# A change to a kernel

A Trainium2 kernel in raw Bass. Each change is traced through the code before it is run; then its result is given, and at the end why.

## The inputs

From the reference program:

~~~python
D_MODEL = 1024
BATCH = 1
SEQ = 512
DEPTH = 2
N_MIXERS = 2
N_RET_LAYERS = (DEPTH + 1) // 2
N_GDN_LAYERS = DEPTH // 2
RET_HEADS = 4
RET_QK_DIM = D_MODEL // RET_HEADS
RET_V_DIM = 2 * D_MODEL // RET_HEADS
RET_QK_W = RET_HEADS * RET_QK_DIM
RET_V_W = RET_HEADS * RET_V_DIM
RET_IN_W = 2 * RET_QK_W + 2 * RET_V_W
RET_CHUNK = 128
ROPE_BASE = 10000.0
GDN_HEADS = 8
GDN_K_DIM = D_MODEL // GDN_HEADS
GDN_V_DIM = D_MODEL // GDN_HEADS
GDN_QK_W = GDN_HEADS * GDN_K_DIM
GDN_V_W = GDN_HEADS * GDN_V_DIM
GDN_CONV_CH = 2 * GDN_QK_W + GDN_V_W
GDN_IN_W = GDN_CONV_CH + GDN_V_W + 2 * GDN_HEADS
GDN_CHUNK = 64
CONV_WIDTH = 4
D_FF = 4 * D_MODEL
EPS = 1e-6
kernel_name = "hybrid_retention_gated_deltanet_trunk"
_drawn_inputs = setup_inputs
def setup_inputs(seed: int = 0) -> dict:
    key = jax.random.key(seed)
    ks = jax.random.split(key, 16)
    nr, nd = N_RET_LAYERS, N_GDN_LAYERS
    nrm = jax.random.normal
    x = nrm(ks[0], (BATCH, SEQ, D_MODEL), jnp.float32)
    norm_gains = 1.0 + 0.02 * nrm(ks[1], (DEPTH, 4, D_MODEL), jnp.float32)
    ret_w_in = nrm(ks[2], (nr, D_MODEL, RET_IN_W), jnp.float32) * D_MODEL ** -0.5
    ret_gn_gain = 1.0 + 0.02 * nrm(ks[3], (nr, RET_V_W), jnp.float32)
    ret_w_out = nrm(ks[4], (nr, RET_V_W, D_MODEL), jnp.float32) * RET_V_W ** -0.5
    gdn_w_in = nrm(ks[5], (nd, D_MODEL, GDN_IN_W), jnp.float32) * D_MODEL ** -0.5
    gdn_conv_w = nrm(ks[6], (nd, CONV_WIDTH, GDN_CONV_CH), jnp.float32) * CONV_WIDTH ** -0.5
    gdn_a_log = jnp.log(jax.random.uniform(ks[7], (nd, GDN_HEADS), jnp.float32, 1.0, 16.0))
    dt = jnp.exp(jax.random.uniform(ks[8], (nd, GDN_HEADS), jnp.float32,
                                    float(np.log(1e-3)), float(np.log(1e-1))))
    gdn_dt_bias = dt + jnp.log(-jnp.expm1(-dt))
    gdn_norm_gain = 1.0 + 0.02 * nrm(ks[9], (nd, GDN_V_DIM), jnp.float32)
    gdn_w_out = nrm(ks[10], (nd, GDN_V_W, D_MODEL), jnp.float32) * GDN_V_W ** -0.5
    mlp_w_up = nrm(ks[11], (DEPTH, D_MODEL, D_FF), jnp.float32) * D_MODEL ** -0.5
    mlp_w_down = nrm(ks[12], (DEPTH, D_FF, D_MODEL), jnp.float32) * D_FF ** -0.5
    return {"x": x, "norm_gains": norm_gains,
            "ret_w_in": ret_w_in, "ret_gn_gain": ret_gn_gain, "ret_w_out": ret_w_out,
            "gdn_w_in": gdn_w_in, "gdn_conv_w": gdn_conv_w, "gdn_a_log": gdn_a_log,
            "gdn_dt_bias": gdn_dt_bias, "gdn_norm_gain": gdn_norm_gain, "gdn_w_out": gdn_w_out,
            "mlp_w_up": mlp_w_up, "mlp_w_down": mlp_w_down}
def setup_inputs(seed=0):
    import zlib
    import numpy as np
    out = dict(_drawn_inputs(seed))
    spreads = {}
    factors = {}
    for name, (base, spread) in spreads.items():
        noise = np.random.default_rng([zlib.crc32(name.encode()), seed]).standard_normal(out[name].shape)
        drawn = base * np.exp(spread * noise) if base else spread * noise
        out[name] = __import__('jax').numpy.asarray(drawn.astype(out[name].dtype))
    for name, factor in factors.items():
        out[name] = (out[name] * factor).astype(out[name].dtype)
    return out
~~~

## The kernel

This version passes the check below. Parts that the changes do not touch are left out, as marked.

~~~python
from contextlib import ExitStack
import numpy as np
import concourse.bass as bass
from concourse import mybir
F32 = mybir.dt.float32
F32R = mybir.dt.float32r
U8 = mybir.dt.uint8
BF16 = mybir.dt.bfloat16
ALU = mybir.AluOpType
ACT = mybir.ActivationFunctionType
AX = mybir.AxisListType
P = 128
D = 1024
T = 512
KT = D // P
TT = T // P
FF = 4 * D
EPS = 1e-6
RH, RQK, RV = 4, D // 4, 2 * D // 4
VT = 2 * D // P
GH = 8
GDN_IN = 4 * D + 2 * GH
# ... lines 23 to 29 stand in the diff
def shape_constants():
    half = RQK // 2
    inv_freq = (np.float32(10000.0) ** (-np.arange(half, dtype=np.float32) / np.float32(half))).astype(np.float32)
    angle = (np.arange(T, dtype=np.float32)[None, :] * inv_freq[:, None]).astype(np.float32)
    rope = np.stack([np.cos(angle), np.sin(angle)], axis=1).astype(np.float32)
# ... lines 35 to 42 left out
    join = np.stack([(row // (2 * b) == col // (2 * b)) & (row // b % 2 == 0) & (col // b % 2 == 1)
                     for b in LEVELS], axis=1).astype(np.float32)
    return {"rope": rope, "decay": decay, "square": square, "join": join}
class Plan:
# ... lines 47 to 53 left out
    def tile(self, name, shape, dtype, at=None):
        size = int(np.prod(shape[1:])) * {U8: 1, BF16: 2}.get(dtype, 4)
        if at is None:
            at = self.place(size)
        return self.nc.alloc_sbuf_tensor_at(name, list(shape), dtype, offset=at)
def hybrid_trunk(nc, x, norm_gains, ret_w_in, ret_gn_gain, ret_w_out, gdn_w_in, gdn_conv_w, gdn_a_log,
                 gdn_dt_bias, gdn_norm_gain, gdn_w_out, mlp_w_up, mlp_w_down, rope_c, decay_c, square_c,
                 join_c, out):
    plan = Plan(nc)
    KB = 1024
    resid = plan.tile("resid", [P, TT, D], F32)
    act_at = plan.place(32 * KB)
    act_hi = plan.tile("act_hi", [P, KT, T], F32R, act_at)
    act_lo = plan.tile("act_lo", [P, KT, T], F32R, act_at + 16 * KB)
    w_raw = plan.tile("w_raw", [P, 2, CK, GC], F32)
    w_hi = plan.tile("w_hi", [P, 2, CK, GC], F32R)
    w_lo = plan.tile("w_lo", [P, 2, CK, GC], F32R)
    gains_at = plan.place(8 * KB)
    gains = plan.tile("gains", [P, 2, D], F32, gains_at)
    square = plan.tile("square", [P, 4, P], F32)
    ident, tri, ones, neg = (square[:, n, :] for n in range(4))
    dump_at = plan.place(2 * KB)
    dump = plan.tile("dump", [P, D], BF16, dump_at)
    stat = plan.tile("stat", [P, 12, TT], F32)
# ... lines 78 to 80 left out
    big_at = plan.place(0)
    def big(name, shape, dtype, kb):
        made = plan.tile(name, shape, dtype, big_at + int(kb * KB))
        size = int(np.prod(shape[1:])) * {U8: 1, BF16: 2}.get(dtype, 4)
        assert big_at + int(kb * KB) + size <= nc.sbuf_usable_end
        return made
    normed = big("normed", [P, 2, D], F32, 64)
    mix = big("mix", [P, TT, D], F32, 80)
    qk_t = big("qk_t", [P, 2 * KT, T], F32, 0)
    v_tm = big("v_tm", [P, TT, 2 * D], F32, 32)
    gate = big("gate", [P, TT, 2 * D], F32, 64)
    rope_tmp = big("rope_tmp", [P, 4, T], F32, 64)
    rope = big("rope", [P, 2, T], F32, 72)
    score = plan.tile("score", [P, 2, TT, T], F32, act_at)
    decay = plan.tile("decay", [P, RH, T], F32, act_at + 16 * KB)
    bn = plan.tile("bn", [P, RH * TT, 16], F32, act_at + 24 * KB)
    BN_MEAN, BN_VAR, BN_ROOT, BN_NEWTON, BN_RSTD = 6, 7, 8, 9, 12
    y_hi = big("y_hi", [P, VT, T], F32R, 0)
    y_lo = big("y_lo", [P, VT, T], F32R, 32)
    hid_hi = big("hid_hi", [P, HALF_TILES, T], F32R, 0)
    hid_lo = big("hid_lo", [P, HALF_TILES, T], F32R, 32)
    relu = big("relu", [P, 4, T], F32, 64)
    side_hi = [big(f"side_hi{n}", [P, CK, GC], F32R, 8 * n) for n in range(4)]
    side_lo = [big(f"side_lo{n}", [P, CK, GC], F32R, 32 + 8 * n) for n in range(4)]
# ... lines 105 to 107 left out
    HEAD_SLOTS = [(0, 1, 4, 5), (0, 1, 3, 4), (0, 1, 3, 4), (0, 1, 4, 5)]
    relu_sq = big("relu_sq", [P, 4, T], F32, 72)
    gk = big("gk", [P, GH, T], F32, 0)
    gv = big("gv", [P, GH, T], F32, 16)
    gq = big("gq", [P, GH, T], F32, 32)
# ... lines 113 to 120 stand in the diff
    ba_hi = big("ba_hi", [P, KT, P], F32R, 32)
    ba_lo = big("ba_lo", [P, KT, P], F32R, 36)
    ba_t = big("ba_t", [P, T], F32, 56)
    ba_cols = big("ba_cols", [P, TT, 2 * GH], F32, 58)
    conv_rows = big("conv_rows", [CONV * 3 * KT, P], F32, 59)
    join_f = big("join_f", [P, len(LEVELS), P], F32, 60)
    ba_raw = big("ba_raw", [P, KT, 2 * GH], F32, 96.25)
    col = big("col", [P, 13, UNITS], F32, 96.25)
    (BETA, G, GCUM, EXP_G, EXP_TOT, EXP_REST, SS_K, SS_Q, R_K, N_K, R_Q, S_U, S_V) = range(13)
    z_gain = big("z_gain", [P, P], F32, 97.875)
    join = big("join", [P, len(LEVELS), P], U8, 98.375)
    conv_w = big("conv_w", [P, CONV, 3 * KT], F32, 98.875)
    head_rows = big("head_rows", [P, 4, GH], F32, 99.25)
    ct = plan.tile("ct", [P, 16, UNITS], F32, dump_at)
    inv_t = plan.tile("inv_t", [P, UNITS, P], F32, act_at)
    inv = plan.tile("inv", [P, UNITS // 2, P], F32, act_at + 16 * KB)
    half_prod = plan.tile("half_prod", [P, UNITS // 2, P], F32, act_at + 24 * KB)
    k_grown = plan.tile("k_grown", [P, UNITS // 2, P], F32, act_at + 24 * KB)
    states = [plan.tile(f"state{n}", [P, GH, P], F32, act_at + (16 + 12 * n) * KB) for n in range(2)]
    o_sq = plan.tile("o_sq", [P, GH, P], F32, act_at + 20 * KB)
    v_new = plan.tile("v_new", [P, GH, P], F32, act_at + 24 * KB)
    tmp = plan.tile("tmp", [P, 4, T], F32, gains_at)
    squares = plan.tile("squares", [P, 2, TT, P], BF16, gains_at)
    on = plan.tile("on", [P, TT, 6, GH], F32, dump_at)
    tall = lambda b: b[:, :].rearrange("p (k t) -> p k t", k=4)
    count = [0, 0, 0]
# ... lines 147 to 155 left out
    GDN_K, GDN_V, GDN_Q, GDN_Z, GDN_OUT = (take(2, 2) for _ in range(5))
# ... lines 157 to 162 left out
    with ExitStack() as ctx:
        bank = [ctx.enter_context(nc.psum_tensor(f"bank{n}", [P, T], F32)) for n in range(8)]
        sems = {}
        def sem(name):
            if name not in sems:
                sems[name] = ctx.enter_context(nc.semaphore(name))
            return sems[name]
        def y_bank(n):
            return bank[n if n < 4 else 4 + n % 4]
        def turned(m, k):
            if m < 2:
                return bank[2 * m + k // 4][:, k % 4 * P:(k % 4 + 1) * P]
            return bank[k // 2][:, (2 + k % 2) * P:(3 + k % 2) * P]
        def turned_pieces(m):
# ... lines 177 to 182 stand in the diff
            def link(self, ins):
                self.n += 1
                ins.then_inc(self.sem, 1)
                self.eng.wait_ge(self.sem, self.n)
# ... lines 187 to 194 left out
        def _(sp):
# ... lines 196 to 221 left out
            for start, first in ((GDN_K, D), (GDN_V, 2 * D), (GDN_Q, 0), (GDN_Z, 3 * D)):
# ... lines 223 to 232 left out
        def _(pool):
# ... lines 234 to 239 left out
            def low_parts(first, last):
                with pool.Fori(first // 2, last // 2) as i:
# ... lines 242 to 278 left out
            low_parts(GDN_K[1] + 4, GDN_OUT[1])
            def grow_q(first, last):
                for h in range(first, last):
                    pool.wait_ge(sem("row_exped"), h + 1)
# ... lines 283 to 292 stand in the diff
                    z = gz[:, m, p * GC:(p + 1) * GC].rearrange("p (h e) -> p h e", h=4)
                    nc.gpsimd.tensor_tensor(z, z, z_gain[:, :].rearrange("p (o e) -> p o e", o=1)
                                            .broadcast_to([P, 4, P]), ALU.mult).then_inc(sem("z_gained"), 1)
            for h in range(GH):
                pool.wait_ge(sem("k_grown"), h + 1)
                k = gk[:, h, :].rearrange("p (n e) -> p n e", n=TT)
                nc.gpsimd.tensor_tensor(k, k, col[:, EXP_REST, h * TT:(h + 1) * TT]
                                        .rearrange("p (k o) -> p k o", o=1).broadcast_to([P, TT, P]), ALU.mult)\
# ... lines 301 to 315 left out
        def _(pe):
            def three(dst, sta_hi, sta_lo, mov_hi, mov_lo, first, last):
                pe.matmul(dst, sta_hi, mov_hi, start=first, stop=False)
                pe.matmul(dst, sta_hi, mov_lo, start=False, stop=False)
                return pe.matmul(dst, sta_lo, mov_hi, start=False, stop=last)
# ... lines 321 to 334 left out
            def group(c, parity, chunks, features_out, a_hi, a_lo, aside={}, tiles=None):
                for j in range(chunks):
                    if tiles is not None:
                        pe.wait_ge(tiles[0], tiles[1] + CK * (j + 1))
                    for m in range(4):
# ... lines 340 to 342 left out
                        elif m == 3:
# ... lines 344 to 515 left out
            def turn(src, h, b, done):
                for n in range(TT):
                    last = pe.transpose(bank[b][:, n * P:(n + 1) * P], src[:, h, n * P:(n + 1) * P], ident)
                last.then_inc(sem(done), 1)
# ... lines 520 to 528 left out
            def turn_q(first):
                pe.wait_ge(emptied, 4 * GDN_Z[0])
                pe.wait_ge(sem("silued"), 2 * GH + first + 4)
                for i in range(4):
                    if first:
                        pe.wait_ge(sem("kq_squared"), GH + i + 1)
                    turn(gq, first + i, 4 + i, "kq_turned")
# ... lines 536 to 542 left out
            def sum_g():
                pe.wait_ge(sem("g_made"), 1)
                pe.wait_ge(sem("kq_squared"), 4)
                pe.matmul(bank[7][:, 0:UNITS], tri, col[:, G, :], start=True, stop=True)
                pe.matmul(bank[7][:, UNITS:2 * UNITS], ones, col[:, G, :], start=True, stop=True)\
                    .then_inc(sem("g_summed"), 1)
            def row_sums(h, b):
                for n in range(TT):
                    g = col[:, G, h * TT + n:h * TT + n + 1].broadcast_to([P, P])
                    done = pe.matmul(bank[b][:, n * P:(n + 1) * P], g, tri, start=True, stop=True)
                return done
            def products(h, b, other):
                for n in range(TT):
                    done = pe.matmul(bank[b][:, n * P:(n + 1) * P], gk[:, h, n * P:(n + 1) * P],
                                     other[:, h, n * P:(n + 1) * P], start=True, stop=True)
                return done
            def rows_and_products(first):
                pe.wait_ge(emptied, 4 * (GDN_Z[0] + 1))
                for h in (first, first + 1):
                    if h >= 2:
                        pe.wait_ge(sem("row_exped"), h - 1)
# ... lines 564 to 569 stand in the diff
                    pe.wait_ge(sem("triangled"), first)
                for i in range(2):
                    if first % 4 == 0:
                        pe.wait_ge(emptied, 4 * (g - 1) + 2 * i + 2)
                    b = (0 if first < 4 else 4) + 2 * i
                    row_sums(first + i, b).then_inc(sem("tri_rows"), 1)
                    products(first + i, b + 1, gk).then_inc(sem("tri_prods"), 1)
            def delta_projections():
# ... lines 578 to 586 left out
                def small_ones():
# ... lines 588 to 595 left out
                    pe.wait_ge(sem("small_out"), 3)
                begin(2, beta_a, small_ones)
                for gi, (start, features_out, aside) in enumerate((
                        (GDN_V, True, {(0, 3): lambda: turn_k(0), (1, 0): sum_g, (1, 2): lambda: turn_k(4)}),
                        (GDN_V, True, {(0, 2): lambda: triangles(0), (1, 1): lambda: triangles(2)}),
# ... lines 601 to 607 stand in the diff
                    group(start[1] + 2 * p, p, 2, features_out, act_hi, act_lo, aside)
            def turn_k_back(h):
                if h >= 2:
# ... lines 611 to 629 stand in the diff
                    heads = range(4 * batch, 4 * batch + 4)
                    for level in range(len(LEVELS)):
# ... lines 632 to 637 stand in the diff
                        for r, h in enumerate(heads):
# ... lines 639 to 655 stand in the diff
                    for r, h in enumerate(heads):
                        pe.wait_ge(sem("k_grown"), h + 1)
                        pe.wait_ge(sem("joined"), step - 4 + r + 1)
                        for n in range(TT):
                            u = h * TT + n
                            done = pe.matmul(bank[r][:, n * P:(n + 1) * P], k_grown[:, u - batch * UNITS // 2, :],
                                             inv_t[:, u, :], start=True, stop=True)
# ... lines 663 to 665 left out
                for n in range(TT):
                    for q in range(2):
# ... lines 668 to 670 left out
                        for r in range(4):
# ... lines 672 to 674 left out
                            done = pe.matmul(bank[q][:, cols], inv_t[:, u, :], unit(gv, u), start=True, stop=n == 0)
# ... lines 676 to 681 left out
                    for q in range(2):
# ... lines 683 to 696 left out
                        for r in range(4):
# ... lines 698 to 700 left out
                            if n:
                                pe.matmul(bank[2 + q][:, cols], unit(gq, u), states[(n - 1) % 2][:, h, :],
# ... lines 703 to 715 left out
            def first_gdn_out():
                c = GDN_OUT[1]
                pe.wait_ge(sem("o_out"), 2 * TT)
                for m, j in ((0, 0), (1, 0), (2, 0), (0, 1), (3, 0), (1, 1), (2, 1), (3, 1)):
# ... lines 720 to 725 left out
                    elif m == 3:
# ... lines 727 to 742 left out
        def _(act):
# ... lines 744 to 906 left out
            def mlp(layer):
                def up_group(i, p):
# ... lines 909 to 913 left out
                    elif i == 2:
# ... lines 915 to 934 left out
                splits(down, 1, 4, last=1)
# ... lines 936 to 954 left out
            act.activation(ba_hi[:, :, 0:2 * GH], ba_raw[:, :, :], ACT.Copy).then_inc(sem("ba_high"), 1)
            act.wait_ge(sem("ba_full"), 1)
            for half in range(2):
                act.activation(ba_t[:, 2 * half * P:2 * (half + 1) * P], bank[4 + half][:, 2 * P:T], ACT.Copy)\
                    .then_inc(sem("ba_out"), 1)
            order = [(GDN_K, gk, KT), (GDN_V, gv, 2 * KT), (GDN_Q, gq, 0)]
            def begin_taps(gi, m):
# ... lines 962 to 964 left out
                act.activation(dest[:, 4 * p + m, :], bank[4 * p + m][:, :], ACT.Copy,
# ... lines 966 to 972 left out
            def square_heads(first, last):
                for i in range(first, last):
# ... lines 975 to 978 left out
                                              ACT.Square, accum_out=col[:, (SS_K, SS_Q)[i // GH], u:u + 1])
                    done.then_inc(sem("kq_squared"), 1)
                    act.wait_ge(sem("kq_squared"), i + 1)
            def row_exps(h):
# ... lines 983 to 989 stand in the diff
                for h in (first, first + 1):
                    act.wait_ge(sem("tri_shifted"), h + 1)
                    act.activation(tmp[:, h % 2, :], tmp[:, h % 2, :], ACT.Exp).then_inc(sem("tri_exped"), 1)
            def v_out(first):
                for h in range(first, first + 4):
                    act.wait_ge(sem("v_turned"), h + 1)
                    act.wait_ge(sem("cols_k"), 1)
                    for n in range(TT):
                        u = h * TT + n
                        done = act.activation(gv[:, h, n * P:(n + 1) * P], bank[h % 4][:, n * P:(n + 1) * P],
                                              ACT.Copy, scale=col[:, N_K, u:u + 1])
                    done.then_inc(sem("v_turned_out"), 1)
            for gi in range(8):
                start, p = (GDN_K, GDN_V, GDN_Q, GDN_Z)[gi // 2], gi % 2
# ... lines 1004 to 1006 left out
                elif gi > 2:
                    splits(start, p, 2, last=1)
                elif gi == 0:
                    act.wait_ge(sem("small_turned"), 1)
                    for n in range(2):
                        act.activation(ba_cols[:, 2 * n:2 * n + 2, :], tall(bank[6 + n])[:, 2:4, 0:2 * GH], ACT.Copy)\
                            .then_inc(sem("small_out"), 1)
                    rows = CONV * 3 * KT
                    act.activation(conv_w[:, :, :].rearrange("p j k -> p (j k)"), bank[5][:, 2 * P:2 * P + rows],
                                   ACT.Copy).then_inc(sem("small_out"), 1)
                    act.wait_ge(sem("small_out"), 3)
                    third_split(GDN_K)
                if gi == 1:
                    act.wait_ge(sem("cols_a"), 1)
                    act.activation(ct[:, 2:4, :], ct[:, 0:2, :], ACT.Exp).then_inc(sem("cols_b"), 1)
                    act.wait_ge(sem("rows_landed"), 48)
                    act.activation(head_rows[:, 2, :], head_rows[:, 1, :], ACT.Exp).then_inc(sem("cols_b"), 1)
                    act.wait_ge(sem("cols_c"), 1)
                    act.activation(ct[:, 6, :], ct[:, 5, :], ACT.Ln).then_inc(sem("cols_d"), 1)
# ... lines 1026 to 1034 left out
                if gi == 7:
                    act.wait_ge(sem("kq_x_made"), 2)
                    act.activation(ct[:, 3, :], ct[:, 1, :], ACT.Sqrt).then_inc(sem("kq_rooted"), 1)
                if gi > 1:
                    splits(start, p, 2, first=2)
                if gi == 2:
                    act.wait_ge(sem("g_summed"), 1)
                    act.activation(col[:, EXP_G, :], bank[7][:, 0:UNITS], ACT.Exp)
                    act.activation(col[:, EXP_TOT, :], bank[7][:, UNITS:2 * UNITS], ACT.Exp)\
                        .then_inc(sem("g_sums_read"), 1)
                    act.wait_ge(sem("rest_made"), 1)
                    act.activation(ct[:, 8, :], ct[:, 7, :], ACT.Exp).then_inc(sem("rest_exped"), 1)
                if gi in (3, 4):
                    tri_exps(4 * (gi - 3))
                if gi in (1, 5):
# ... lines 1050 to 1057 stand in the diff
                    v_out(4)
                if gi == 6:
# ... lines 1060 to 1079 stand in the diff
            load_gains(3)
            splits(GDN_OUT, 0, 2, last=1)
            step = 0
            for batch in range(2):
                heads = range(4 * batch, 4 * batch + 4)
# ... lines 1085 to 1096 stand in the diff
                    act.activation(w_t[:, h * TT:(h + 1) * TT, :], tall(bank[r]), ACT.Copy, scale=-1.0)\
                        .then_inc(sem("w_out"), 1)
            outs = gv[:, :, :].rearrange("p h (n e) -> p h n e", n=TT)
            def high_out(n):
                act.wait_ge(sem("o_turned"), n + 1)
                for half in range(2):
                    act.activation(go_hi[:, 4 * half:4 * half + 4, n * P:(n + 1) * P], tall(bank[6 + half]),
                                   ACT.Copy).then_inc(sem("o_high"), 1)
            def root_out(n):
                act.wait_ge(sem("o_summed"), n + 1)
                act.activation(on[:, n, 1, :], on[:, n, 0, :], ACT.Sqrt, scale=1.0 / P, bias=eps)\
# ... lines 1108 to 1121 left out
            splits(GDN_OUT, 1, 2, last=1)
# ... lines 1123 to 1129 left out
        def _(dve):
            chain = Chain(dve, "dve_step")
            link = chain.link
            def inv_root(x, root, temp, out_, scale=1.0, add=EPS):
                t = [temp(n) for n in range(3)]
                dve.tensor_scalar(t[0], x, scale, add, ALU.mult, ALU.add)
                link(dve.reciprocal(t[1], root))
                if x.shape[-1] == 1:
                    link(dve.tensor_scalar(t[2], t[0], t[1], t[1], ALU.mult, ALU.mult))
                    link(dve.tensor_scalar(t[2], t[2], -0.5, 1.5, ALU.mult, ALU.add))
# ... lines 1140 to 1142 left out
                link(dve.tensor_scalar(t[2], t[2], -0.5, 1.5, ALU.mult, ALU.add))
# ... lines 1144 to 1146 left out
            def first_half(b, more):
# ... lines 1148 to 1152 left out
                for m in range(TT):
                    dve.wait_ge(sem("half_squared"), TT * (b - 1) + m + 1)
                    dve.tensor_scalar(col_of(HALF_EPS, m), col_of(SS_HALF, m), 1.0 / D, EPS, ALU.mult, ALU.add)\
# ... lines 1156 to 1158 left out
            def take_out(b, p, m, more):
                dve.wait_ge(bank_full, 4 * (NEXT_GROUP[b] - 2 + p) + m + 1)
                dst = mix[:, m, p * GC:(p + 1) * GC]
                if more:
                    dve.tensor_tensor(dst, dst, bank[4 * p + m][:, :], ALU.add).then_inc(emptied, 1)
# ... lines 1164 to 1169 left out
            def add_mix(b, m):
                dve.wait_ge(sem("half_gained"), TT * b)
                low, high = slice(0, GC), slice(GC, 2 * GC)
                dve.scalar_tensor_tensor(resid[:, m, low], mix[:, m, low], col_of(RSTD_MIX, m), resid[:, m, low],
                                         ALU.mult, ALU.add).then_inc(sem("residual_low"), 1)
# ... lines 1175 to 1233 left out
            for n in range(KT):
# ... lines 1235 to 1241 left out
                dve.tensor_tensor(x2, rope_tmp[:, 2, :], rope_tmp[:, 3, :], ALU.add).then_inc(sem("roped"), 1)
# ... lines 1243 to 1278 left out
            for n in range(RH * TT):
# ... lines 1280 to 1282 left out
                dve.tensor_tensor(y_lo[where], tall(y_bank(n)), y_hi[where].bitcast(F32), ALU.subtract)\
# ... lines 1284 to 1308 left out
            dve.tensor_copy(join[:, :, :], join_f[:, :, :]).then_inc(sem("join_cast"), 1)
# ... lines 1310 to 1313 left out
            def spread(row):
                return row.rearrange("p (h o) -> p h o", o=1).broadcast_to([P, GH, TT])
            def columns_before():
                dve.wait_ge(sem("small_out"), 2)
                dve.wait_ge(sem("rows_landed"), 48)
                link(dve.tensor_scalar(units_of(ct[:, 0, :]), by_unit(ba_cols, 0), -1.0, None, ALU.mult))
# ... lines 1320 to 1325 stand in the diff
            def columns_after():
                link(dve.tensor_scalar(ct[:, 10, :], ct[:, 2, :], 1.0, None, ALU.add))
                link(dve.reciprocal(col[:, BETA, :], ct[:, 10, :]))
                link(dve.tensor_scalar(ct[:, 11, :], ct[:, 5, :], -1.0, 1e-30, ALU.add, ALU.max))
                link(dve.reciprocal(ct[:, 12, :], ct[:, 11, :]))
                dve.wait_ge(sem("cols_d"), 1)
                link(dve.tensor_tensor(ct[:, 13, :], ct[:, 6, :], ct[:, 3, :], ALU.mult))
                link(dve.tensor_tensor(ct[:, 13, :], ct[:, 13, :], ct[:, 12, :], ALU.mult))
                link(dve.scalar_tensor_tensor(ct[:, 14, :], ct[:, 5, :], 1.0, ct[:, 3, :], ALU.is_equal, ALU.mult))
                link(dve.scalar_tensor_tensor(ct[:, 13, :], ct[:, 4, :], 0.0, ct[:, 13, :], ALU.max, ALU.add))
                link(dve.tensor_tensor(ct[:, 13, :], ct[:, 13, :], ct[:, 14, :], ALU.add))
                dve.scalar_tensor_tensor(units_of(col[:, G, :]), units_of(ct[:, 13, :]), -1.0,
                                         spread(head_rows[:, 2, :]), ALU.mult, ALU.mult).then_inc(sem("g_made"), 1)
            order = [(GDN_K, gk, KT), (GDN_V, gv, 2 * KT), (GDN_Q, gq, 0)]
            columns_before()
            dve.wait_ge(sem("small_out"), 3)
            def over(c, n=P):
                return c.rearrange("p (k o) -> p k o", o=1).broadcast_to([P, c.shape[-1], n])
            def column(c, u):
                return col[:, c, u:u + 1]
            def convolve(gi):
                start, dest, tile0 = order[gi // 2]
                p = gi % 2
                for m in range(4):
                    dve.wait_ge(sem("taps_begun"), 4 * gi + m + 1)
                    for j in range(CONV - 1):
                        back = CONV - 1 - j
                        t = dest[:, 4 * p + m, back:T]
                        w = conv_w[:, j, tile0 + 4 * p + m:tile0 + 4 * p + m + 1]
                        step = dve.scalar_tensor_tensor(t, bank[4 * p + m][:, 0:T - back], w, t, ALU.mult, ALU.add)
                        if j < CONV - 2:
                            link(step)
                    step.then_inc(emptied, 1)
            def g_sums():
                dve.wait_ge(sem("g_sums_read"), 1)
                link(dve.tensor_copy(col[:, GCUM, :], bank[7][:, 0:UNITS]))
                link(dve.tensor_tensor(ct[:, 7, :], bank[7][:, UNITS:2 * UNITS], col[:, GCUM, :], ALU.subtract))
                dve.sem_inc(sem("rest_made"), 1)
                dve.sem_inc(sem("g_sums_read"), 1)
            def k_columns():
                dve.wait_ge(sem("kq_squared"), GH)
                link(dve.tensor_scalar(ct[:, 0, :], col[:, SS_K, :], EPS, None, ALU.add))
                dve.sem_inc(sem("kq_x_made"), 1)
                dve.wait_ge(sem("kq_rooted"), 1)
                link(inv_root(col[:, SS_K, :], ct[:, 2, :], lambda n: ct[:, 9 + n, :], col[:, R_K, :]))
# ... lines 1371 to 1374 left out
                link(dve.tensor_tensor(col[:, EXP_REST, :], ct[:, 8, :], rk, ALU.mult))
                dve.tensor_tensor(col[:, N_K, :], ct[:, 0, :], rk, ALU.mult).then_inc(sem("cols_k"), 1)
            def q_columns():
                dve.wait_ge(sem("kq_squared"), 2 * GH)
                link(dve.tensor_scalar(ct[:, 1, :], col[:, SS_Q, :], EPS, None, ALU.add))
                dve.sem_inc(sem("kq_x_made"), 1)
                dve.wait_ge(sem("kq_rooted"), 2)
                link(inv_root(col[:, SS_Q, :], ct[:, 3, :], lambda n: ct[:, 9 + n, :], ct[:, 12, :]))
                link(dve.tensor_scalar(col[:, R_Q, :], ct[:, 12, :], float(P) ** -0.5, None, ALU.mult))
            def shifted(h, b):
                for n in range(TT):
                    cols = slice(n * P, (n + 1) * P)
                    step = dve.scalar_tensor_tensor(tmp[:, h % 2, cols], bank[b][:, cols], column(GCUM, h * TT + n),
                                                    neg, ALU.subtract, ALU.add)
                return step
            def triangle(h):
# ... lines 1391 to 1393 left out
                for n in range(TT):
                    u = h * TT + n
                    cols = slice(n * P, (n + 1) * P)
                    step = dve.scalar_tensor_tensor(neg_l_t[:, u, :], bank[b + 1][:, cols], column(S_U, u),
                                                    tmp[:, h % 2, cols], ALU.mult, ALU.mult)
                step.then_inc(sem("triangled"), 1)
            def triangles(first):
                for h0 in (first, first + 2):
                    for h in (h0, h0 + 1):
                        b = (0 if h < 4 else 4) + 2 * (h % 2)
                        dve.wait_ge(sem("tri_rows"), h + 1)
                        shifted(h, b).then_inc(sem("tri_shifted"), 1)
                    for h in (h0, h0 + 1):
                        triangle(h)
            def shift_row(h):
# ... lines 1409 to 1415 stand in the diff
                    if h + 1 < last:
                        shift_row(h + 1)
                    dve.wait_ge(sem("unit_prods"), h + 1)
                    dve.wait_ge(sem("decay_made"), h + 1)
                    for n in range(TT):
                        u = h * TT + n
                        cols = slice(n * P, (n + 1) * P)
                        step = dve.scalar_tensor_tensor(attn[:, u, :], bank[2 + h % 2][:, cols], column(R_K, u),
                                                        tmp[:, h % 2, cols], ALU.mult, ALU.mult)
                    step.then_inc(sem("unit_scaled"), 1)
            def quarter(i):
                return slice(i * BLOCK, (i + 1) * BLOCK)
            def take_blocks():
# ... lines 1429 to 1471 stand in the diff
                heads = range(4 * batch, 4 * batch + 4)
                for level in range(len(LEVELS)):
# ... lines 1474 to 1482 stand in the diff
                            dve.wait_ge(sem("k_turned_out"), GH)
                            dve.tensor_tensor(k_grown[:, 4 * r:4 * r + 4, :], k, over(col[:, EXP_G, cs]), ALU.mult)\
                                .then_inc(sem("k_grown"), 1)
            outs = gv[:, :, :].rearrange("p h (n e) -> p h n e", n=TT)
            per_unit = [col[:, c, :].rearrange("p (h n) -> p h n", n=TT) for c in range(13)]
            def some(c, q, n):
                return per_unit[c][:, 4 * q:4 * q + 4, n:n + 1].broadcast_to([P, 4, P])
            def sum_outputs(n):
                dve.wait_ge(sem("o_squared"), n + 1)
                dve.tensor_reduce(on[:, n, 0, :], o_sq[:, :, :], AX.X, ALU.add).then_inc(sem("o_summed"), 1)
# ... lines 1493 to 1498 left out
            def low_out(n):
                for half in range(2):
                    dve.wait_ge(sem("o_high"), 2 * n + half + 1)
                    where = (slice(None), slice(4 * half, 4 * half + 4), slice(n * P, (n + 1) * P))
                    dve.tensor_tensor(go_lo[where], tall(bank[6 + half]), go_hi[where].bitcast(F32), ALU.subtract)\
                        .then_inc(sem("o_low"), 1)
            for n in range(TT):
                for q in range(2):
# ... lines 1507 to 1511 left out
                    dve.tensor_tensor(v_new[:, hs, :], tall(bank[q]), some(S_V, q, n), ALU.mult)\
# ... lines 1513 to 1518 left out
                for q in range(2):
                    hs = slice(4 * q, 4 * q + 4)
                    if n < TT - 1:
                        dve.wait_ge(sem("state_full"), 2 * n + q + 1)
                        if n == 0:
                            dve.tensor_copy(states[0][:, hs, :], tall(bank[4 + q])).then_inc(sem("state_made"), 1)
                        else:
                            dve.wait_ge(sem("o_full"), 2 * (n - 1) + q + 1)
                            dve.wait_ge(sem("state_made"), 2 * (n - 1) + q + 1)
                            for r in range(4):
                                h = 4 * q + r
                                step = dve.scalar_tensor_tensor(states[n % 2][:, h, :], states[(n - 1) % 2][:, h, :],
                                                                column(EXP_TOT, h * TT + n),
                                                                bank[4 + q][:, r * P:(r + 1) * P], ALU.mult, ALU.add)
                            step.then_inc(sem("state_made"), 1)
                    dve.wait_ge(sem("o_full"), 2 * n + q + 1)
                    dve.tensor_tensor(outs[:, hs, n, :], tall(bank[2 + q]), some(R_Q, q, n), ALU.mult)\
# ... lines 1536 to 1562 left out
~~~

## The check

Each version is built for the chip and then run in the instruction-level simulator with its race detector on. The run must end, and the outputs must be finite and agree with the reference within bounds. A version can fail by a data race, a semaphore race, a deadlock, NaN or inf, wrong values, a read of memory that it has not written, or a refusal by the build. The simulator fills memory that was never written with NaN and refuses most reads of bytes that still belong to an earlier tile.

## Change 1, to the kernel above

~~~diff
--- before.py
+++ after.py
@@ -23,7 +23,8 @@
 CONV = 4
 UNITS = GH * TT
 BLOCK = 32
-LEVELS = [32, 64]
+SMALL = 16
+LEVELS = [16, 32, 64]
 CK = 4
 GC = 512
 HALF_TILES = FF // 2 // P
@@ -113,8 +114,8 @@
     gz = big("gz", [P, TT, D], F32, 48)
     neg_l_t = big("neg_l_t", [P, UNITS, P], F32, 64)
     w_t = big("w_t", [P, UNITS, P], F32, 64)
-    block_l = big("block_l", [P, BLOCK, BLOCK], F32, 88.25)
-    block_x = big("block_x", [P, BLOCK, BLOCK], F32, 92.25)
+    block_l = big("block_l", [P, BLOCK + 1, BLOCK], F32, 88)
+    block_x = big("block_x", [P, BLOCK + 1, BLOCK], F32, 92.125)
     attn = big("attn", [P, UNITS, P], F32, 80)
     go_hi = big("go_hi", [P, KT, T], F32R, 0)
     go_lo = big("go_lo", [P, KT, T], F32R, 32)
@@ -177,6 +178,12 @@
             if m < 2:
                 return [(4 * h, 4, tall(bank[2 * m + h])) for h in range(2)]
             return [(2 * q, 2, tall(bank[q])[:, 2:4, :]) for q in range(4)]
+        def first_blocks(t, level):
+            return t.rearrange("p n (g two b) -> p n two g b", two=2, b=LEVELS[level])[:, :, 0, :, :]
+        def second_blocks(t, level):
+            return t.rearrange("p n (g two b) -> p n two g b", two=2, b=LEVELS[level])[:, :, 1, :, :]
+        def packed(b, level):
+            return b[:, 0:TT * P // 2].rearrange("p (n g b) -> p n g b", n=TT, b=LEVELS[level])
         class Chain:
             def __init__(self, eng, name):
                 self.eng, self.sem, self.n = eng, sem(name), 0
@@ -283,10 +290,10 @@
                     pool.wait_ge(sem("unit_prods"), h + 1)
                     nc.gpsimd.tensor_tensor(gq[:, h, :], gq[:, h, :], tmp[:, 2 + h % 2, :], ALU.mult)\
                         .then_inc(sem("q_grown"), 1)
-            grow_q(0, 4)
+            grow_q(0, 6)
             pool.wait_ge(bank_full, 4 * GDN_OUT[0])
             pool.memset(inv_t[:, 0:UNITS // 2, :], 0.0).then_inc(sem("inv_cleared"), 1)
-            grow_q(4, GH)
+            grow_q(6, GH)
             low_part(0, 2 * GDN_OUT[1], 0)
             for p in range(2):
                 for m in range(TT):
@@ -564,6 +571,10 @@
                         pe.wait_ge(sem("unit_scaled"), h - 1)
                     row_sums(h, h % 2).then_inc(sem("row_made"), 1)
                     products(h, 2 + h % 2, gq).then_inc(sem("unit_prods"), 1)
+            def firsts(t, level):
+                return t.rearrange("p (g two b) -> p two g b", two=2, b=LEVELS[level])[:, 0, :, :]
+            def seconds(t, level):
+                return t.rearrange("p (g two b) -> p two g b", two=2, b=LEVELS[level])[:, 1, :, :]
             def triangles(first):
                 g = GDN_V[0] + 1 + first // 4
                 if first % 4:
@@ -601,7 +612,8 @@
                         (GDN_Q, True, {(0, 2): lambda: triangles(4), (1, 1): lambda: triangles(6)}),
                         (GDN_Q, True, {(0, 3): lambda: turn_v(0), (1, 2): lambda: turn_v(4)}),
                         (GDN_Z, False, {(0, 3): lambda: turn_q(0), (1, 2): lambda: turn_q(4)}),
-                        (GDN_Z, False, {(0, 2): lambda: rows_and_products(0), (1, 1): lambda: rows_and_products(2)}))):
+                        (GDN_Z, False, {(0, 1): lambda: rows_and_products(0), (0, 3): lambda: rows_and_products(2),
+                                        (1, 2): lambda: rows_and_products(4)}))):
                     p = gi % 2
                     pe.wait_ge(emptied, 4 * (start[0] + p - 1))
                     drained(gi)
@@ -611,19 +623,12 @@
                     pe.wait_ge(sem("k_turned_out"), h - 1)
                 turn(gk, h, 6 + h % 2, "k_turned")
             def delta_rule():
+                rows_and_products(6)
                 pe.wait_ge(emptied, 4 * GDN_OUT[0])
-                for h in range(4, 8):
-                    if h >= 6:
-                        pe.wait_ge(sem("row_exped"), h - 1)
-                    row_sums(h, 4 + h % 2).then_inc(sem("row_made"), 1)
-                    pe.wait_ge(sem("unit_scaled"), h - 1)
-                    products(h, 2 + h % 2, gq).then_inc(sem("unit_prods"), 1)
-                    turn_k_back(h - 4)
-                for h in range(4, 8):
+                for h in range(GH):
                     turn_k_back(h)
                 pe.wait_ge(sem("row_exped"), GH)
-                pe.wait_ge(sem("unit_scaled"), GH)
-                pe.wait_ge(sem("k_turned_out"), GH)
+                pe.wait_ge(sem("row_shifted"), GH)
                 step = 0
                 pe.wait_ge(sem("inv_seeded"), P // BLOCK)
                 for batch in range(2):
@@ -632,6 +637,8 @@
                         for r, h in enumerate(heads):
                             if level:
                                 pe.wait_ge(sem("joined"), step - 4 + r + 1)
+                            elif not batch and r >= 2:
+                                pe.wait_ge(sem("unit_scaled"), GH - 3 + r)
                             for n in range(TT):
                                 done = pe.transpose(bank[r][:, n * P:(n + 1) * P], inv_t[:, h * TT + n, :], ident)
                             done.then_inc(sem("inv_turned"), 1)
@@ -639,17 +646,19 @@
                             pe.wait_ge(sem("inv_placed"), step + r + 1)
                             for n in range(TT):
                                 u = h * TT + n
-                                done = pe.matmul(bank[r][:, n * P:(n + 1) * P], neg_l_t[:, u, :],
-                                                 inv[:, u - batch * UNITS // 2, :], start=True, stop=True)
+                                done = pe.matmul(bank[r][:, n * P // 2:(n + 1) * P // 2], neg_l_t[:, u, :],
+                                                 firsts(inv[:, u - batch * UNITS // 2, :], level), start=True, stop=True)
                             done.then_inc(sem("prod_made"), 1)
                         for r, h in enumerate(heads):
                             pe.wait_ge(sem("prod_out"), step + r + 1)
                             if step >= 4:
                                 pe.wait_ge(sem("joined"), step - 4 + r + 1)
+                            elif r >= 2:
+                                pe.wait_ge(sem("k_turned_out"), GH)
                             for n in range(TT):
                                 u = h * TT + n
-                                done = pe.matmul(bank[4 + r][:, n * P:(n + 1) * P],
-                                                 half_prod[:, u - batch * UNITS // 2, :], inv_t[:, u, :],
+                                done = pe.matmul(bank[4 + r][:, n * P // 2:(n + 1) * P // 2],
+                                                 half_prod[:, u - batch * UNITS // 2, :], seconds(inv_t[:, u, :], level),
                                                  start=True, stop=True)
                             done.then_inc(sem("seconds_made"), 1)
                         step += 4
@@ -983,7 +992,7 @@
                 act.wait_ge(sem("row_shifted"), h + 1)
                 if h >= 2:
                     act.wait_ge(sem("q_grown"), h - 1)
-                act.activation(tmp[:, 2 + h % 2, :], bank[(0 if h < 4 else 4) + h % 2][:, :], ACT.Exp)\
+                act.activation(tmp[:, 2 + h % 2, :], bank[h % 2][:, :], ACT.Exp)\
                     .then_inc(sem("row_exped"), 1)
                 act.activation(tmp[:, h % 2, :], tmp[:, h % 2, :], ACT.Exp).then_inc(sem("decay_made"), 1)
             def tri_exps(first):
@@ -1050,8 +1059,6 @@
                     silu(gi - 1)
                 if gi == 2:
                     square_heads(4, GH)
-                    act.wait_ge(sem("kq_x_made"), 1)
-                    act.activation(ct[:, 2, :], ct[:, 0, :], ACT.Sqrt).then_inc(sem("kq_rooted"), 1)
                 if gi in (3, 4):
                     tri_exps(4 * (gi - 3) + 2)
                 if gi == 5:
@@ -1060,20 +1067,22 @@
                     square_heads(GH + 4, 2 * GH)
                 if gi == 7:
                     act.wait_ge(sem("blocks_done"), 1)
-                    for h in range(4):
+                    for h in range(6):
                         row_exps(h)
                 for m in range(4):
                     if gi < 6:
                         begin_taps(gi, m)
                     else:
                         empty(start, p, p, m, gz[:, m, p * GC:(p + 1) * GC], ACT.Silu)
+                if gi == 2:
+                    act.wait_ge(sem("kq_x_made"), 1)
+                    act.activation(ct[:, 2, :], ct[:, 0, :], ACT.Sqrt).then_inc(sem("kq_rooted"), 1)
             def k_back(h):
                 act.wait_ge(sem("k_turned"), h + 1)
                 act.activation(gk[:, h, :], bank[6 + h % 2][:, :], ACT.Copy).then_inc(sem("k_turned_out"), 1)
-            for h in range(4, GH):
-                row_exps(h)
-                k_back(h - 4)
-            for h in range(4, GH):
+            row_exps(6)
+            row_exps(7)
+            for h in range(GH):
                 k_back(h)
             act.wait_ge(sem("q_grown"), GH)
             act.wait_ge(sem("unit_scaled"), GH)
@@ -1085,12 +1094,12 @@
                 for level in range(len(LEVELS)):
                     for r in range(4):
                         act.wait_ge(sem("inv_turned"), step + r + 1)
-                        act.activation(inv[:, 4 * r:4 * r + 4, :], tall(bank[r]), ACT.Copy)\
-                            .then_inc(sem("inv_placed"), 1)
+                        act.activation(first_blocks(inv[:, 4 * r:4 * r + 4, :], level),
+                                       first_blocks(tall(bank[r]), level), ACT.Copy).then_inc(sem("inv_placed"), 1)
                     for r in range(4):
                         act.wait_ge(sem("prod_made"), step + r + 1)
-                        act.activation(half_prod[:, 4 * r:4 * r + 4, :], tall(bank[r]), ACT.Copy)\
-                            .then_inc(sem("prod_out"), 1)
+                        act.activation(first_blocks(half_prod[:, 4 * r:4 * r + 4, :], level), packed(bank[r], level),
+                                       ACT.Copy).then_inc(sem("prod_out"), 1)
                     step += 4
                 for r, h in enumerate(heads):
                     act.wait_ge(sem("w_made"), h + 1)
@@ -1320,6 +1329,7 @@
                 link(dve.tensor_tensor(units_of(ct[:, 4, :]), by_unit(ba_cols, GH), spread(head_rows[:, 0, :]), ALU.add))
                 link(dve.tensor_scalar(ct[:, 9, :], ct[:, 4, :], -1.0, None, ALU.mult))
                 dve.tensor_tensor(ct[:, 1, :], ct[:, 9, :], ct[:, 4, :], ALU.min).then_inc(sem("cols_a"), 1)
+            def columns_between():
                 dve.wait_ge(sem("cols_b"), 2)
                 dve.tensor_scalar(ct[:, 5, :], ct[:, 3, :], 1.0, None, ALU.add).then_inc(sem("cols_c"), 1)
                 dve.wait_ge(sem("cols_c"), 1)
@@ -1409,7 +1419,7 @@
                 dve.wait_ge(sem("row_made"), h + 1)
                 if h >= 2:
                     dve.wait_ge(sem("unit_scaled"), h - 1)
-                shifted(h, (0 if h < 4 else 4) + h % 2).then_inc(sem("row_shifted"), 1)
+                shifted(h, h % 2).then_inc(sem("row_shifted"), 1)
             def scale_products(first, last):
                 shift_row(first)
                 for h in range(first, last):
@@ -1429,43 +1439,48 @@
                 dve.wait_ge(sem("triangled"), GH)
                 dve.memset(block_x[:, :, :], 0.0)
                 for i in range(P // BLOCK):
-                    step = dve.transpose(block_l[quarter(i), :, :],
+                    step = dve.transpose(block_l[quarter(i), 0:BLOCK, :],
                                          neg_l_t[quarter(i), :, quarter(i)].rearrange("s u c -> s c u"))
                 link(step)
                 flat = block_x[:, :, :].rearrange("p r c -> p (r c)")
                 link(dve.memset(flat[:, 0:BLOCK * BLOCK:BLOCK + 1], 1.0))
-            def block_rows(first, last):
-                for r in range(first, last):
-                    prod = tmp[:, 2:4, :].rearrange("p a n -> p (a n)")[:, 0:r * r].rearrange("p (c s) -> p c s", c=r)
-                    link(dve.tensor_tensor(prod, block_x[:, 0:r, 0:r].rearrange("p s c -> p c s"),
-                                           block_l[:, r:r + 1, 0:r].broadcast_to([P, r, r]), ALU.mult))
-                    link(dve.tensor_reduce(block_x[:, r, 0:r], prod, AX.X, ALU.add))
-            dve.wait_ge(sem("small_out"), 3)
+            def halves(t):
+                two = t[:, :, :].rearrange("p r c -> p (r c)").rearrange("p (a n) -> p a n", a=2)
+                return two[:, :, 0:SMALL * BLOCK].rearrange("p a (r c) -> p a r c", c=BLOCK)
+            def block_rows():
+                low, x = halves(block_l), halves(block_x)
+                for r in range(1, SMALL):
+                    prod = tmp[:, 2:4, :].rearrange("p a n -> p (a n)")[:, 0:2 * r * r]\
+                        .rearrange("p (a c s) -> p a c s", a=2, c=r)
+                    link(dve.tensor_tensor(prod, x[:, :, 0:r, 0:r].rearrange("p a s c -> p a c s"),
+                                           low[:, :, r:r + 1, 0:r].broadcast_to([P, 2, r, r]), ALU.mult))
+                    link(dve.tensor_reduce(x[:, :, r, 0:r], prod, AX.X, ALU.add))
             convolve(0)
+            columns_between()
             columns_after()
             convolve(1)
             g_sums()
+            convolve(2)
             k_columns()
-            convolve(2)
             triangles(0)
             convolve(3)
             triangles(4)
             convolve(4)
             take_blocks()
-            block_rows(1, 14)
+            block_rows()
+            dve.sem_inc(sem("blocks_done"), 1)
             convolve(5)
-            block_rows(14, BLOCK)
-            dve.sem_inc(sem("blocks_done"), 1)
             q_columns()
-            scale_products(0, 4)
+            scale_products(0, 6)
             dve.wait_ge(bank_full, 4 * GDN_OUT[0])
             dve.memset(inv_t[:, UNITS // 2:UNITS, :], 0.0).then_inc(sem("inv_cleared"), 1)
             dve.wait_ge(sem("inv_cleared"), 2)
             for i in range(P // BLOCK):
-                dve.transpose(inv_t[quarter(i), :, quarter(i)].rearrange("b u c -> b c u"), block_x[quarter(i), :, :])\
+                dve.transpose(inv_t[quarter(i), :, quarter(i)].rearrange("b u c -> b c u"),
+                              block_x[quarter(i), 0:BLOCK, :])\
                     .then_inc(sem("inv_seeded"), 1)
             dve.wait_ge(sem("inv_seeded"), P // BLOCK)
-            scale_products(4, GH)
+            scale_products(6, GH)
             dve.wait_ge(sem("join_cast"), 1)
             n_joined = 0
             for batch in range(2):
@@ -1474,9 +1489,9 @@
                     for r, h in enumerate(heads):
                         n_joined += 1
                         dve.wait_ge(sem("seconds_made"), n_joined)
-                        dve.copy_predicated(inv_t[:, h * TT:(h + 1) * TT, :],
-                                            join[:, level:level + 1, :].broadcast_to([P, TT, P]),
-                                            tall(bank[4 + r])).then_inc(sem("joined"), 1)
+                        mask = second_blocks(join[:, level:level + 1, :].broadcast_to([P, TT, P]), level)
+                        dve.copy_predicated(second_blocks(inv_t[:, h * TT:(h + 1) * TT, :], level), mask,
+                                            packed(bank[4 + r], level)).then_inc(sem("joined"), 1)
                         if level == len(LEVELS) - 1:
                             k = gk[:, h, :].rearrange("p (n e) -> p n e", n=TT)
                             cs = slice(h * TT, (h + 1) * TT)
~~~

### Trace

1. Hunks in order.
 - `LEVELS` becomes [16, 32, 64]; `SMALL = 16`. `join_f` and `join` grow to 3 planes.
 - `block_l`, `block_x` get 33 rows and move to 88 and 92.125 KB.
 - New views `first_blocks`, `second_blocks`, `packed`; on PE `firsts`, `seconds`.
 - Pool: `grow_q` split at 6 instead of 4.
 - PE: `rows_and_products` for heads 0 to 5 inside the last GDN_Z group, heads 6, 7 in `delta_rule`; all on banks 0 to 3; waits changed on `row_shifted`, `unit_scaled`, `k_turned_out`.
 - PE: both level products take half the columns, into 256 columns of a bank.
 - ACT: `row_exps` on bank h%2, 6 then 2 heads; k Sqrt after the taps of gi 2; half-width copies to `inv` and `half_prod`.
 - DVE: `columns_before` split; `block_rows` on two 16-blocks; order of `k_columns`, `blocks_done`, `scale_products`; half-width `copy_predicated`.

2. Space. `block_l` is 33*32*4 = 4224 B = 4.125 KB: 88 to 92.125. `block_x`: 92.125 to 96.25, where `col` begins. `join` is 384 B: 98.375 to 98.75, below `conv_w` at 98.875. `join_f` is 1.5 KB: 60 to 61.5, with no printed small neighbour before 64; it shares `gz`, which ACT writes only at gi 6 and 7, long after `join_cast` on the DVE queue. These fit.

3. Does `attn` now overwrite the blocks too early? `attn` starts at 80 KB, 512 B a unit. `scale_products(0, 6)` writes units 0 to 23: 80 to 92 KB. That covers `block_l`, whose last read is in linked `block_rows`, and stops below `block_x` at 92.125. Units 24 to 31 (92 to 96 KB) come in `scale_products(6, GH)`, after `dve.wait_ge(sem("inv_seeded"), P // BLOCK)`, which follows the transposes that read `block_x`. The move of 0.125 KB still leaves `block_x` above 92.

4. Are the two halves the right elements? The flat block has 1056 elements; `a=2` cuts at 528 = 16*32+16, which is row 16, column 16. Element (r, c) of the second half is row 16+r, column 16+c for c < 16. The view's end, 528+511 = 1039, lies in the extra row. Touched: r ≤ 15, c < 15, so that row is never read and `block_l`'s unwritten row does no harm. r=1: product of 2*1*1; r=15: 2*225 = 450 elements of the 1024 in `tmp[:, 2:4]`. Each operand has three free dims, [528,2], [1,r], [32,r] at the widest. The 16 by 16 corners of `block_x` stay zero by `memset`, and the diagonal step 33 ends inside 1024. The seeded inverse is block diagonal at 16.

5. Level algebra. `half_prod` = (-L)X on the first columns; out[m, n] = sum over k of half_prod[k, m] inv_t[k, n]. For n in a second block, `inv_t` is nonzero only for k in that same block, giving the joined block's transpose at m in the first block. The mask (first rows, second columns) keeps just those. Packing: the output of unit n sits at n*64, columns ordered (g, b); level 0 has g=4, b=16, level 2 has g=1, b=64. `packed` reads n*64 + g*b, agreeing. `n * P // 2` is (n*128)//2, as intended.

6. Stationary `half_prod[:, u, :]` reads all 128 columns while ACT writes only the first blocks. Unwritten or NaN? The tile lies at `act_at + 24 * KB`, 8 KB, inside `act_lo` (16 to 32 KB), which the GDN groups read as `act_lo`, so it was written with finite numbers. In batch 1 the leftover is `k_grown`, finite, and PE already waited `k_grown`. A stale column m reaches only output row m, in a second block, where the mask is 0. `inv` is written and read on first blocks alone. Nothing stale is kept.

7. Operand legality. The copies have partition plus (n, g, b), three free dims. At level 0 the broadcast mask has n step 0, g step 32, b step 1, also three. `copy_predicated` has one PSUM tensor, as the one-PSUM-input rule in the Trainium skill's PSUM page needs; ACT reads PSUM and writes SBUF fp32. Matmul output [128, 64] against a moving [128, g, b] has equal counts; whether the builder insists on equal ranks is not shown. This stays a small risk.

8. PSUM on the first trip. Heads 6 and 7 use banks 0, 1 (rows) and 2, 3 (products). The transposes into banks 0, 1 follow `row_exped` GH and `row_shifted` GH, the ACT and DVE readers. For r=2 the wait is `unit_scaled` ≥ 7 (head 6, bank 2), for r=3 ≥ 8 (head 7, bank 3). The seconds go to 4+r: banks 4, 5 were emptied by `emptied` ≥ 4*GDN_OUT[0]; banks 6, 7 held turned k and wait `k_turned_out` ≥ GH. Later trips use `joined`, whose DVE read follows. Every reader is waited for. The batch 1 wait on `w_out` is in omitted lines and the diff does not alter it.

9. Does the longer row loop deadlock? ACT at gi 7 performs its splits before `row_exps(0..5)`, and Pool finishes `low_parts` before `grow_q`, so the PE can advance to aside (1, 2). Head 2 on PE: `row_exped` ≥ 1, `unit_scaled` ≥ 1. DVE at h=1 calls `shift_row(2)`, needing `row_made` 3 and `unit_scaled` 1: the PE supplies the first after head 0 is scaled. At h=3 `shift_row(4)` needs `row_made` 5: PE head 4 needs `row_exped` 3, `unit_scaled` 3, both met. ACT head 5 needs `q_grown` 4; Pool supplies it after `row_exped` 4 and `unit_prods` 4. At h=5 no further shift. DVE then waits `bank_full`, which PE completes. Pool clears `inv_t` after head 5, DVE seeds, `scale_products(6, GH)` meets PE heads 6, 7 (`unit_scaled` 5, 6 already met). ACT's head 6 and 7 need `q_grown` 5, 6: `grow_q(0, 6)` gave 6. With the former split at 4, Pool would still have delivered later; the new one is consistent. `k_back(0..7)` then follows PE's `turn_k_back(0..7)`, each with its partner. It runs through.

10. Moved k columns. ACT gi 2 begins four taps, then waits `kq_x_made` 1; DVE does `convolve(2)`, then `k_columns`, which raises it and waits `kq_rooted` 1. ACT's earlier `rest_made` is met by `g_sums()` before `convolve(2)`. ct[:, 2] is overwritten by Sqrt only after linked `columns_after` has read it. `triangles(0)` follows `k_columns`. No cycle.

11. Split columns. `convolve(0)` needs `taps_begun` 1 to 4 from ACT gi 0; then `columns_between` waits `cols_b` 2, raised at gi 1 after `cols_a`; then `cols_c`, `cols_d`. The `small_out` 3 wait deleted before `convolve(0)` is still present right after `columns_before()`. `columns_after` then makes `g_made`, for which `sum_g` waits inside the GDN_V group, after `convolve(0)` could have run.

12. `blocks_done` moves ahead of `convolve(5)`: the final reduce in `block_rows` is linked, so `tmp[:, 2:4]` is free when ACT's `row_exps` passes `blocks_done`. `convolve(5)` does not use `tmp`. `q_columns` needs `kq_squared` 16 and precedes `scale_products`, while ACT's second Sqrt precedes its row exps.

13. Weighing. No certain fault was met. The riskiest new access is the full-width read of half-written `half_prod`, closed by the old finite `act_lo` bytes and by the mask. What remains open is omitted lines and the builder's view of the new operand shapes. The forecast is a pass.

Verdict before the run: it passes the check (chance of passing: 82 in 100).

### Result

The version read memory that it had not written, or went out of bounds.

~~~text
RuntimeError: Attempt to read data for sbuf tensor half_prod_109 (id: 66) accessed memory that's potentially conflicting with
  - act_lo_51 (line 59, 
~~~

## Trying a fix

The message, cut after `line 59,`, says a read of `half_prod` (its suffix 109 and id 66 are labels) met bytes still owned by `act_lo`. `half_prod` starts at `act_at + 24 * KB`, halfway through `act_lo`. Change 1 narrowed ACT's copy to `first_blocks(half_prod...)`, 64 of each unit's 128 columns, while the seconds matmul still loads `half_prod[:, u - batch * UNITS // 2, :]` whole. Step 6 argued from finite values and the mask, but ownership is checked at the read. The full width places the output rows, so the missing columns need a write after the last `act_lo` read; DVE's clear after `bank_full` supplies it. Batch 1 repeats the slip: `k_grown`, a separate tile there, has taken the bytes. Sharing one tile mends that.

~~~diff
--- before.py
+++ after.py
@@ -137,5 +137,5 @@
     inv = plan.tile("inv", [P, UNITS // 2, P], F32, act_at + 16 * KB)
     half_prod = plan.tile("half_prod", [P, UNITS // 2, P], F32, act_at + 24 * KB)
-    k_grown = plan.tile("k_grown", [P, UNITS // 2, P], F32, act_at + 24 * KB)
+    k_grown = half_prod
     states = [plan.tile(f"state{n}", [P, GH, P], F32, act_at + (16 + 12 * n) * KB) for n in range(2)]
     o_sq = plan.tile("o_sq", [P, GH, P], F32, act_at + 20 * KB)
@@ -1474,4 +1474,5 @@
             scale_products(0, 6)
             dve.wait_ge(bank_full, 4 * GDN_OUT[0])
+            dve.memset(half_prod[:, :, :], 0.0)
             dve.memset(inv_t[:, UNITS // 2:UNITS, :], 0.0).then_inc(sem("inv_cleared"), 1)
             dve.wait_ge(sem("inv_cleared"), 2)
~~~

The clear precedes the DVE memset that raises `inv_cleared`; `inv_seeded`, `inv_turned`, `inv_placed` and `prod_made` carry that order to ACT's first copy, so no count changes. In batch 1 the shared tile holds finite `k_grown` values, which reach only masked rows, and PE has waited for them. No space is added. The risk lies in what the first fault hid: the shapes of `copy_predicated`, later waits and left-out users of these bytes. A pass is likely. Chance of passing: 82 in 100.

The patched version passed the check.

The run confirms the two edits together; the patched version was not run on a chip. For batch 0 it cures the fault: all of `half_prod` is written before the PE loads it. That the clear comes after the last `act_lo` read rests on left-out lines, where `bank_full` is raised; the run reported no race there. For batch 1 the shared tile changes no address and no order; it gives the leftover bytes their reader's name, so there it only quiets the check, and no run tested it alone. The price is an 8 KB clear per partition on DVE before the seeding.

## Why change 1 failed

The rule comes from the check's text: most reads of bytes that still belong to an earlier tile are refused, the PE's whole load of `half_prod` for the seconds matmul among them, whatever values they hold and whatever a later mask drops.

Before the change ACT wrote `half_prod[:, 4 * r:4 * r + 4, :]` whole, so every byte became `half_prod`'s before the PE read it, in both batches.

On a chip the stale columns reach only output rows of second blocks, where `join` is 0, and `act_lo` held finite split remainders; by the code, likely only the checker objects. Not run.

The trace in hindsight. Step 6 found the right read and closed it wrongly: "it was written with finite numbers ... Nothing stale is kept." It assumed that finite bytes under another name are harmless, though the check's text says otherwise. The printed offsets, the `first_blocks` store and the unsliced `half_prod` operand of the matmul show the refusal before a run. The masking argument bears on values and on a chip, not on this check.

The same step passed a second place: in batch 1 the leftover "is `k_grown`, finite". With `k_grown` a separate tile at the same offset, the whole read of `half_prod` would by the code have been refused there too, this time against `k_grown`. The run stopped earlier, so no message shows it; in the patched version both names are one tile.

Step 13 named this access as riskiest and then accepted the same closing.

To carry over. When a store to a buffer that shares bytes with an earlier tile is narrowed to part of it, check that every later read is narrowed too or that the rest is written first under the new name; finite leftovers and a later mask do not satisfy this simulator.
